# A change to a kernel

A Trainium2 kernel in raw Bass. Each change is traced through the code before it is run; then its result is given, and at the end why.

## The inputs

From the reference program:

~~~python
D_MODEL = 1024
BATCH = 1
SEQ = 512
DEPTH = 2
GRID_W = 64
N_MEM = 256
EPS = 1e-6
POOL_WIDTH = D_MODEL // 2
POOL_GROUPS = 4
POOL_GROUP_W = POOL_WIDTH // POOL_GROUPS
POOL_WINDOWS = (2, 4, 8, 16)
MLA_HEADS = 8
MLA_NOPE = 64
MLA_ROPE = 32
MLA_V = 64
MLA_QK = MLA_NOPE + MLA_ROPE
Q_LORA = D_MODEL // 4
KV_LORA = D_MODEL // 8
ROPE_THETA = 10000.0
Q_BLOCK = 128
W_IN_EVEN = POOL_WIDTH + Q_LORA + KV_LORA + MLA_ROPE
MIX_EVEN = POOL_WIDTH + MLA_HEADS * MLA_V
NA_HEADS = 16
NA_HEAD_DIM = 64
NA_KH = 8
NA_KW = 16
NA_WIDTH = NA_HEADS * NA_HEAD_DIM
MEM_HEADS = 4
MEM_HEAD_DIM = D_MODEL // MEM_HEADS
D_FF = 4 * D_MODEL
CTX_LEN = 256
N_RET_HEADS = 4
RET_HEAD_DIM = 128
N_GLA_HEADS = 4
GLA_KEY_DIM = 64
GLA_VAL_DIM = 128
GLA_GATE_RANK = 16
GLA_GATE_NORM = 16.0
D_FF_2 = 4 * D_MODEL
CHUNK = 64
ROPE_BASE = 10000.0
LN2 = 0.6931471805599453
RET_W = N_RET_HEADS * RET_HEAD_DIM
GLA_K = N_GLA_HEADS * GLA_KEY_DIM
GLA_V = N_GLA_HEADS * GLA_VAL_DIM
MIX_W = RET_W + GLA_V
def setup_inputs(seed=0):
    out = dict(first_inputs(seed))
    for name, value in second_inputs(seed + 1).items():
        if name != "x":
            out[name + "_2"] = value
    return out
def setup_inputs(seed=0):
    import zlib
    import numpy as np
    out = dict(_drawn_inputs(seed))
    spreads = {}
    factors = {'mix_norm_g': 4.163,
     'xattn_norm_g': 8.0,
     'mem_q_g': 8.0,
     'mem_tok_norm_g': 8.0,
     'mem_k_g': 8.0,
     'pool_scale': 4.696,
     'q_lora_g': 8.0,
     'kv_lora_g': 8.0,
     'mla_q_g': 8.0,
     'mla_k_g': 8.0,
     'na_q_g': 8.0,
     'na_k_g': 8.0,
     'na_rpb': 7.082,
     'ctx_2': 2.776,
     'norm1_g_2': 8.0,
     'gla_gate_b_2': 8.0,
     'gla_norm_g_2': 28.604,
     'norm2_g_2': 8.0,
     'final_g_2': 7.203}
    for name, (base, spread) in spreads.items():
        noise = np.random.default_rng([zlib.crc32(name.encode()), seed]).standard_normal(out[name].shape)
        drawn = base * np.exp(spread * noise) if base else spread * noise
        out[name] = jnp.asarray(drawn.astype(out[name].dtype))
    for name, factor in factors.items():
        out[name] = (out[name] * factor).astype(out[name].dtype)
    return out
~~~

## The kernel

This version passes the check below. Parts that the changes do not touch are left out, as marked.

~~~python
from contextlib import ExitStack
import concourse.bass as bass
import numpy as np
from concourse import mybir
F = mybir.dt.float32
R = mybir.dt.float32r
ALU = mybir.AluOpType
ACT = mybir.ActivationFunctionType
AX = mybir.AxisListType.X
EPS = 1e-6
S, C, D = 512, 256, 1024
NEG = -1.0e30
# ... lines 13 to 15 left out
TERMS = ((0, 0), (0, 1), (1, 0))
# ... lines 17 to 31 left out
class Issued:
    def __init__(self, eng, ins):
        self.eng, self.ins = eng, ins
    def then_inc(self, *label):
        g = self.eng
        g.n += 1
        if self.ins is not None:
            self.ins.then_inc(g.sem, 1)
        g.name(label, g.sem, g.n)
class Transfer:
    def __init__(self, eng, ins):
        self.eng, self.ins = eng, ins
    def then_inc(self, sem, *label):
        g = self.eng
        g.sent[id(sem)] = g.sent.get(id(sem), 0) + 16
        if self.ins is not None:
            self.ins.then_inc(sem, 16)
        g.name(label, sem, g.sent[id(sem)])
class Engine:
    def __init__(self, e, sem, counts):
        self.e, self.sem, self.counts, self.n, self.seen, self.sent = e, sem, counts, 0, {}, {}
    def name(self, label, sem, value):
        if label:
            assert self.counts.get(label, (sem, value))[1] == value, label
            if self.e is None:
                assert label not in self.counts, label
                self.counts[label] = (sem, value)
    def wait_ge(self, *label):
        if label and self.e is None:
            return
        sem, value = self.counts[label] if label else (self.sem, self.n)
        if self.seen.get(id(sem), 0) < value:
            self.seen[id(sem)] = value
            if self.e is not None:
                self.e.wait_ge(sem, value)
    def matmul(self, o, l, r, start, stop):
        return Issued(self, self.e and self.e.matmul(o, l, r, start=start, stop=stop, skip_group_check=True))
# ... lines 69 to 99 left out
        self.bank, self.ps, self.t0, self.n, self.opens = bank, ps, t0, n, opens
class Tile:
    def __init__(self, m, c0, views):
        self.m, self.c0, self.views = m, c0, views
class Use:
    def __init__(self, n, i, kc, ncols):
        self.n, self.i, self.kc, self.ncols = n, i, kc, ncols
        self.pairs, self.tiles = [], []
# ... lines 108 to 113 left out
def program(nc, A, out):
# ... lines 115 to 117 left out
    s_pe, s_act, s_dve, s_sp, s_pool = sem("pe_done"), sem("act_done"), sem("dve_done"), sem("sp_done"), sem("pool_done")
# ... lines 119 to 162 left out
    X = place([128, 8, S])
    YB = at[0]
    Y = place([128, 4096])
    CX = Y[:, 0:2048].rearrange("p (k t) -> p k t", k=8)
# ... lines 167 to 174 left out
    MOD = [place([128, 48, 2]) for _ in range(2)]
    GM = place([128, 4, 8])
# ... lines 177 to 179 left out
    RS = [place([128, S]) for _ in range(2)]
# ... lines 181 to 183 left out
    DYN = at[0]
    HR2 = place([128, 2, 8, S + C], R, DYN)
# ... lines 186 to 188 left out
    P = [ctx.enter_context(nc.psum_tensor(f"ps{i}", [128, 512], F)) for i in range(8)]
# ... lines 190 to 203 left out
    def feat(i, ms, segs, c0s=None):
# ... lines 205 to 220 left out
        u.segs = segs
# ... lines 222 to 231 left out
    def cols(w, c0s):
# ... lines 233 to 235 left out
    def mlp(w1, w2, segs):
        f1, f2 = {}, {}
# ... lines 238 to 246 left out
    U = Tiles()
    bl = cols(A["w_mem_kv"], range(0, 2048, 256))
    U.kvk = [feat(bl[b], two(b), ctx_only) for b in range(4)]
    U.kvv = [toks(bl[4 + b], [4, 5]) for b in range(4)]
    U.mix_out, U.mq, U.mo, U.ff = {}, {}, {}, {}
# ... lines 252 to 263 left out
        U.mix_out[l] = [feat(i, two(b), lat) for b, i in enumerate(cols(w, q4))]
        U.mq[l] = [feat(i, two(b), lat) for b, i in enumerate(cols(A["w_mem_q"][l], q4))]
        U.mo[l] = [feat(i, two(b), lat) for b, i in enumerate(cols(A["w_mem_o"][l], q4))]
        U.ff[l] = mlp(A["w_ff1"][l], A["w_ff2"][l], lat)
    U.rq, U.rk, U.rv, U.rg, U.gq, U.gk, U.kt, U.gv, U.gg, U.gd, U.out2, U.ff2 = ({} for _ in range(12))
    for l in range(2):
        segs = both if l == 0 else lat
        bl = cols(A["w_in_2"][l], [1536, 1792, 3072, 3328, 3360, 2304, 2048, 2560, 2816, 0, 256, 512, 768, 1024, 1280])
        U.rg[l] = [feat(bl[b], two(b), segs) for b in range(2)]
        U.gg[l] = [feat(bl[2 + b], two(b), segs) for b in range(2)]
        U.gd[l] = feat(bl[4], [0], both, [128])
        U.gk[l] = feat(bl[5], [0, 1], both)
        U.kt[l] = toks(bl[5], list(range(6)))
        U.gq[l] = feat(bl[6], [0, 1], segs)
        U.gv[l] = [toks(bl[7 + b], list(range(6))) for b in range(2)]
        U.rq[l] = [feat(bl[9 + b], two(b), segs) for b in range(2)]
        U.rk[l] = [feat(bl[11 + b], two(b), both) for b in range(2)]
        U.rv[l] = [toks(bl[13 + b], list(range(6))) for b in range(2)]
        setno[0] = 0
        U.out2[l] = [feat(i, two(b), segs) for b, i in enumerate(cols(A["w_out_2"][l], q4))]
        U.ff2[l] = mlp(A["w_mlp1_2"][l], A["w_mlp2_2"][l], segs)
    mod_steps = [s for s in range(32) if s % 4 != 1 or s < 5 or s > 21][:24]
    def whole(u):
        return ("mm", u.n, u.tiles[-1].m)
# ... lines 288 to 293 left out
        return ("mm", u.n, u.tiles[min(x | 1, len(u.tiles) - 1)].m)
# ... lines 295 to 308 left out
    E0.R, E0.U, E0.U2 = [ar([128, S + 32]) for _ in range(4)], ar([128, S + 32]), ar([128, S + 32])
# ... lines 310 to 412 left out
    def gla_banks(l):
        seq, work = [], gla_work(l)
        for u in gla_units(l):
            if u[0] == "gate" and u[2] < 6:
                seq.append(("gx", u[1], u[2]))
            elif u[0] == "gate" and u[2] < 9:
                seq += [("gend", u[1], i) for i in two(u[2] - 6)]
            elif u[0] in ("cum", "kv"):
                seq += [(*u, z) for z in range(2)]
            elif u[0] == "work":
                d, y = u[1:]
                seq += [("inside", d, x) for x in ((0, 1) if y == 0 else (y + 1,)) if x < len(work)] + [("gout", d, y)]
            elif u[0] == "sum" and u[1] < len(gla_sums(l)):
                seq.append(u)
        return {u: 4 + x % 4 for x, u in enumerate(seq)}
# ... lines 428 to 437 left out
    def tensor(pe):
        free = {b: [] for b in range(8)}
        def opening(b):
            for label in free[b]:
                pe.wait_ge(*label)
        def weights(u):
            pe.wait_ge("lo", u.i, 1)
            hl = HL[u.i % 2]
            return [hl[:, a, :].rearrange("p (k n) -> p k n", k=u.kc) for a in range(2)]
        def feature(u, x, ready_k):
            wv = weights(u)
            for pair in u.pairs:
                for kk in range(u.kc):
                    for label in ready_k(kk):
                        pe.wait_ge(*label)
                    for t in pair:
                        for (a, b) in TERMS:
                            first, last = kk == 0 and (a, b) == (0, 0), kk == u.kc - 1 and (a, b) == (1, 0)
                            for v in t.views:
                                if first and v.opens:
                                    opening(v.bank)
                                ins = pe.matmul(v.ps, wv[a][:, kk, t.c0:t.c0 + 128], x[:, b, kk, v.t0:v.t0 + v.n],
                                                first and v.opens, last)
                            if last:
                                ins.then_inc("mm", u.n, t.m)
# ... lines 463 to 468 stand in the diff
                v = t.views[0]
                for kk in range(8):
                    for label in ready_k(kk):
                        pe.wait_ge(*label)
                    for (a, b) in TERMS:
                        first, last = kk == 0 and (a, b) == (0, 0), kk == 7 and (a, b) == (1, 0)
                        if first and v.opens:
                            opening(v.bank)
                        ins = pe.matmul(v.ps, x[:, b, kk, 128 * t.m:128 * t.m + 128], wv[a][:, kk, :], first, last)
                ins.then_inc("mm", u.n, t.m)
                free[v.bank] = ([] if v.opens else free[v.bank]) + [("ev", u.n, t.m, 0)]
        def square_sum(key, bank, n, ks, buf, count=8):
            for k in ks:
                if k == 0:
                    opening(bank)
                pe.wait_ge("square", key, k)
                pe.matmul(P[bank][:, 0:n], cst("ones"), buf[k % 2][:, 0:n], k == 0, k == count - 1).then_inc(
                    "sumsq", key, k)
            free[bank] = [("rs", key)]
        def last_sums(key, segs):
            for s, n in enumerate(segs):
                opening(6 + s)
                pe.wait_ge("added", (key, s), 5)
                pe.matmul(P[6 + s][:, 0:n], cst("ones"), RS[s][:, 0:n], True, False)
            for s, n in enumerate(segs):
                for k in (6, 7):
                    pe.wait_ge("square", (key, s), k)
                    pe.matmul(P[6 + s][:, 0:n], cst("ones"), (SQ, TMP)[s][k % 2][:, 0:n], False, k == 7).then_inc("sumsq", (key, s), k)
                free[6 + s] = [("eb" if key in ("xat0", "xat1") else "rs", (key, s))]
        def head_sum(key, bank, ones_, n, rows_, bufs):
            opening(bank)
            for j, b in enumerate(bufs):
                pe.wait_ge("hsq", key, j)
                pe.matmul(P[bank][0:rows_, 0:n], ones_, SQ[b][0:rows_, 0:n], j == 0, j == len(bufs) - 1).then_inc(
                    "hss", key, j)
            free[bank] = [("rs", key)]
        def attention(key, nh, nk, scores, sc_ready, sbanks, tbanks, vw, vm, dst, sb, pt, prep):
# ... lines 506 to 519 left out
            for h in range(-1, nh + 1):
                for q in range(4):
                    if h + 1 < nh:
                        for label in sc_ready(h + 1):
                            pe.wait_ge(*label)
# ... lines 525 to 547 left out
        def project_out(us, x, ready_k, key=None, segs=()):
            for u in us:
                feature(u, x, ready_k)
            if key is not None:
                last_sums(key, segs)
        def feed_forward(ff, tiles, x, ready_k, key, segs, l=None):
            f1, f2 = ff
            step = [0]
            def modulate():
# ... lines 557 to 563 left out
                for m in range(2):
                    for c in range(2):
                        ins = pe.matmul(P[7][:, 2 * m + c:2 * m + c + 1], tiles.ACC[b % 2][:, c, 128 * m:128 * m + 128],
                                        cst("ones", 128, 1), True, True)
# ... lines 568 to 573 stand in the diff
                        last_sums(f"ff{l}", segs)
                    modulate()
            up(0)
            for j in range(8):
                if j < 7:
                    up(j + 1)
                for u in f2[j]:
                    feature(u, tiles.HID[j % 2], lambda kk: [("hidden", key, j, kk, si) for si in range(len(segs))])
# ... lines 582 to 584 left out
        def normed(key, streams=1):
            return lambda kk: [("nlo", key, kk, s) for s in range(streams)]
# ... lines 587 to 594 left out
        square_sum(("mem", 0), 6, C, range(8), SQ)
        pe.wait_ge("x_in", 3)
        for b in range(4):
            feature(U.kvk[b], HR2, normed("mem"))
# ... lines 599 to 605 left out
            if b > 0:
                head_sum(("mk", b - 1), 6, cst("ones"), C, 128, (0, 1))
        for b in range(4):
            tokens(U.kvv[b], HR2, normed("mem"))
            if b == 0:
                head_sum(("mk", 3), 6, cst("ones"), C, 128, (0, 1))
            square_sum(("mix0", 0), 7, S, two(b), SQ)
        feature(U.mla_kv, HR1, normed("mix0"))
        feature(U.mla_q, HR1, normed("mix0"))
        head_sum("kvl", 7, cst("ones"), S, 128, (0,))
        feature(U.pool[0], HR1, normed("mix0"))
# ... lines 617 to 620 left out
        free[7] = [("krt",)]
        feature(U.pool[1], HR1, normed("mix0"))
# ... lines 623 to 636 left out
        for x, (kind, n) in enumerate(latent):
# ... lines 638 to 642 left out
            else:
                for kk in range(2):
# ... lines 645 to 651 left out
        free[6] = [("rs", "mlar")]
# ... lines 653 to 748 left out
        for b in range(4):
            tokens(U.na_v[b], HR1, normed("mix1"))
# ... lines 751 to 780 left out
        def neighbour_values(h):
# ... lines 782 to 785 left out
            for q in range(4):
                for c0, t0, n in [(128 * q, 128 * q + 64, 128)] if q < 3 else [(384, 448, 64), (448, 0, 64)]:
                    for z in range(2):
                        ins = pe.matmul(P[bk][r0:r0 + 64, t0:t0 + n], O1.V[:, (q + z) % 4, 64 * h:64 * h + 64],
                                        O1.PT[h % 2][:, z, c0:c0 + n], q == 0 and z == 0, t0 == 0 and z == 1)
# ... lines 791 to 802 left out
        project_out(U.mix_out[1], O1.M, lambda kk: [("ol", "na", 2 * kk), ("ol", "na", 2 * kk + 1)])
        memory_attention(1)
        pe.wait_ge("ctx_in", 1)
        for k in range(8):
            bk = k % 4
            opening(bk)
            for i in range(2):
                ins = pe.transpose(P[bk][:, 128 * i:128 * i + 128], CIN[i][:, 128 * k:128 * k + 128], cst("ident"))
            ins.then_inc("ctxT", k)
# ... lines 812 to 818 stand in the diff
                opening(bk)
                for k in range(4):
                    kk = 4 * part + k
                    pe.wait_ge("nlo", "fin", kk, 0)
# ... lines 823 to 829 stand in the diff
            src = (H.Q if m < 4 else H.K)[:, m % 4, 0:S]
            bk = 6 + m % 2
            u = (U.rq if m < 4 else U.rk)[l][(m % 4) // 2]
            opening(bk)
            pe.wait_ge("ev", u.n, m % 4, 0)
# ... lines 835 to 842 stand in the diff
        feature(U.gq[l], HR2, x)
        for u in U.gv[l]:
            tokens(u, HR2, x)
        for b, u in enumerate(U.rq[l] + U.rk[l]):
            feature(u, HR2, x)
# ... lines 848 to 850 left out
        for b, u in enumerate(U.rv[l]):
            tokens(u, HR2, x)
# ... lines 853 to 863 left out
        def key_scores(y):
            h, i, q0, n, first, last = tasks[y]
# ... lines 866 to 871 left out
        def values(y):
            h, i, q0, n, first, last = tasks[y]
            ob = out_bank(l, h, int(q0 > 0))
            if first:
                opening(ob)
            pe.wait_ge("decayed", l, y)
            pe.matmul(P[ob][:, 0:n], H.V[:, i, 128 * h:128 * h + 128], SQ[y % 2][:, 0:n], first, last).then_inc("rpv", l, y)
            if last:
                free[ob] = [("fcopy", l, h, int(q0 > 0))]
        def ret(u):
# ... lines 882 to 894 left out
            elif u[0] == "var":
# ... lines 896 to 899 left out
                pe.matmul(P[bk][:, 0:n], cst("ones"), RS[z][:, 0:n], True, True).then_inc("sumsq", ("fin", l, h, z), 0)
# ... lines 901 to 962 left out
        def gla(u):
# ... lines 964 to 992 left out
            elif u[0] == "sum" and u[1] < len(gla_sums(l)):
# ... lines 994 to 997 left out
                pe.matmul(P[bk][:, 0:segs[z][1]], cst("ones"), H.KS[x % 2][:, 0:segs[z][1]], True, True).then_inc(
                    "sumsq", ("gla", l), x)
# ... lines 1000 to 1003 left out
        project_out(U.out2[l], HR2, lambda kk: [("clo", l, kk, z) for z in range(len(segs))], f"n2_{l}", [n for _, n in segs])
        feed_forward(U.ff2[l], FF2, HR2, normed(f"n2_{l}", len(segs)), "n1_1" if l == 0 else "fin", [n for _, n in segs])
    def scalar(act):
# ... lines 1007 to 1019 left out
        def start(u):
            convert(u.i + 1)
        def square(j, src, n, rows_, label, *after):
# ... lines 1023 to 1026 left out
            act.activation(SQ[j][0:rows_, 0:n], src, ACT.Square).then_inc(*label)
        def squares_of(key, bufs, src, n, ks, after):
            for k in ks:
                if bufs is SQ:
                    square(k % 2, src[:, k, :], n, 128, ("square", key, k), after(k))
                    sq_free[k % 2] = ("sumsq", key, k)
                else:
                    if k >= 2:
                        act.wait_ge("sumsq", key, k - 2)
                    act.wait_ge(*after(k))
                    act.activation(bufs[k % 2][:, 0:n], src[:, k, :], ACT.Square).then_inc("square", key, k)
        def square_of(key, s, src, n, k, after):
            if k == 0:
                act.wait_ge(*rs_free[s])
                o = RS[s]
# ... lines 1042 to 1048 left out
            act.activation(o[:, 0:n], src[:, k, :], ACT.Square).then_inc("square", (key, s), k)
            if k == 0:
                rs_free[s] = ("added", (key, s), 5)
            elif s == 0 and k > 5:
                sq_free[k % 2] = ("sumsq", (key, s), k)
        def roots(items, inv_n):
            for (key, ps, rows_, r, label) in items:
                if rs_free[r] is not None:
                    act.wait_ge(*rs_free[r])
                act.wait_ge(*label)
                act.activation(RS[r][0:rows_, 0:ps.shape[-1]], ps, ACT.Ln, bias=EP[0:rows_, 0:1], scale=inv_n).then_inc(
                    "ln", key)
            for (key, ps, rows_, r, label) in items:
# ... lines 1062 to 1074 stand in the diff
                        act.activation(blocked(o), by_columns(v), ACT.Copy).then_inc("nhi", key, k, s)
                    elif sh is None:
                        act.activation(o, v, ACT.Copy).then_inc("nhi", key, k, s)
                    else:
                        act.activation(o, v, ACT.Identity, bias=sh(k)).then_inc("nhi", key, k, s)
            for s in range(len(streams)):
                rs_free[s] = ("nlo", key, 7, s)
# ... lines 1082 to 1085 left out
        def head_root(key, ps, r, inv_n, last, free):
            roots([(key, ps, 128, r, ("hss", key, last))], inv_n)
            rs_free[r] = free
        def scaled_root(key, ps, r, free):
            act.wait_ge(*rs_free[r])
            act.wait_ge("mean", key)
            act.activation(RS[r][:, :], ps, ACT.Ln).then_inc("ln", key)
            act.wait_ge("ln", key)
            act.activation(RS[r][:, :], RS[r][:, :], ACT.Exp, scale=-0.5).then_inc("guess", key)
            rs_free[r] = free
        def raise_tile(key, gain, k, after, cols=None):
            act.wait_ge(*after)
            if cols is None:
                act.activation(HR1[:, 0, k, :], X[:, k, :], ACT.Copy, scale=vec(gain, k)).then_inc("nhi", key, k, 0)
            else:
                v = TMP[k % 2][:, :]
                if k >= 2:
                    act.wait_ge("nlo", key, k - 2, 0)
                act.activation(v, X[:, k, :], ACT.Copy, scale=vec(gain, k)).then_inc("nv", key, k, 0)
                act.wait_ge("nv", key, k, 0)
                act.activation(blocked(HR1[:, 0, k, :]), cols(v), ACT.Copy).then_inc("nhi", key, k, 0)
# ... lines 1107 to 1145 left out
        def project_out(us, key, streams, gain=None):
# ... lines 1147 to 1151 left out
                            raise_tile(key, gain, m, ("ev", u.n, m, 0))
                        square_of(key, s, dst, n, m, ("ev", u.n, m, s))
        def feed_forward(ff, tiles, nkey, key, segs, streams, l=None):
            f1, f2 = ff
            at_t = [0]
            def up_late(j):
                for u in f1[j]:
# ... lines 1159 to 1162 left out
                    for x, t in enumerate(u.tiles):
                        act.wait_ge("ev", u.n, t.m, 0)
                        act.activation(TMP[x][:, :], TMP[x][:, :], ACT.Square).then_inc("sqr", key, j, t.m, 0)
                        if j >= 2:
                            act.wait_ge(*whole(f2[j - 2][1]))
                        act.wait_ge("sqr", key, j, t.m, 0)
                        act.activation(tiles.HID[j % 2][:, 0, t.m, :], TMP[x][:, :], ACT.Copy).then_inc("hidden_hi", key, j, t.m, 0)
            def up(j):
                if l is not None:
                    return up_late(j)
                for u in f1[j]:
                    start(u)
                    for t in u.tiles:
                        for z, v in enumerate(t.views):
# ... lines 1177 to 1186 left out
                            if j >= 2:
                                act.wait_ge(*whole(f2[j - 2][1]))
# ... lines 1189 to 1209 left out
        for k in range(0, 8, 2):
            act.wait_ge("memT", k)
            act.activation(K0.MT[:, k, :], P[k % 4][:, 0:C], ACT.Copy).then_inc("memT_out", k)
# ... lines 1213 to 1244 left out
        act.activation(E0.KR[64:96, :], u.tiles[1].views[0].ps[96:128, :], ACT.Copy).then_inc("ev", u.n, 7, 0)
# ... lines 1246 to 1260 left out
        for x, (kind, n) in enumerate(latent):
            ps = P[latent_banks[x % 6]][:, :]
            act.wait_ge("pk" if kind == "k" else "pq", n)
            act.wait_ge(*(("psum", x - 4) if x >= 4 else ("hss", "ql", 1) if x < 2 else ("nlo", "mix0", 7, 0)))
# ... lines 1265 to 1308 left out
        def memory_attention(l):
# ... lines 1310 to 1314 left out
                act.activation(MA.Q[:, 2 * b, :], u.tiles[0].views[0].ps, ACT.Copy).then_inc("ev", u.n, 2 * b, 0)
# ... lines 1316 to 1319 left out
            act.wait_ge(*whole(U.mq[l][3]))
# ... lines 1321 to 1325 left out
            project_out(U.mo[l], f"ff{l}", [(X, S)], f"ff_g{l}")
            feed_forward(U.ff[l], FF1, f"ff{l}", "mix1" if l == 0 else "n1_0", [S], [(X, S)], l)
        memory_attention(0)
        for b, u in enumerate(U.na_qk):
# ... lines 1330 to 1334 left out
                act.activation(O1.Q[:, m, 0:448], u.tiles[0].views[0].ps[:, 64:512], ACT.Copy).then_inc("ev", u.n, m, 0)
            else:
                act.activation(O1.K[:, m - 8, :], u.tiles[0].views[0].ps, ACT.Copy).then_inc("ev", u.n, m, 0)
            for m in two(b):
                head_squares(("na", m), (m % 2,), [(O1.Q if m < 8 else O1.K)[:, m % 8, :]], S, [("ev", u.n, m, 0)])
            if b == 0:
                roots([(("mix1", 0), P[6][:, :], 128, 0, ("sumsq", ("mix1", 0), 7))], 1.0 / D)
# ... lines 1342 to 1356 left out
        act.wait_ge(*whole(U.na_v[3]))
# ... lines 1358 to 1376 left out
        project_out(U.mix_out[1], "xat1", [(X, S)], "xat_g1")
        memory_attention(1)
        for k in range(0, 8, 2):
            act.wait_ge("ctxT", k)
            act.wait_ge("pv", ("xat", 1), 3, 1)
            act.activation(CX[:, k, :], P[k % 4][:, 0:C], ACT.Copy).then_inc("ctxT_out", k)
        squares_of(("n1_0", 1), TMP, CX, C, range(8), lambda k: ("ctxT_out", k))
        for l in range(2):
            hybrid_scalar(act, l, start, square, sq_free, rs_free, roots, norm, project_out, feed_forward)
        roots([(("fin", 0), P[6][:, :], 128, 0, ("sumsq", ("fin", 0), 7))], 1.0 / D)
        for i in range(4):
            act.wait_ge("outT", i, 0)
            act.activation(OT[i][:, 0:512], P[2 * (i % 2)][:, :], ACT.Copy).then_inc("out_part", i, 0)
# ... lines 1390 to 1396 stand in the diff
                for t in u.tiles:
                    act.wait_ge(*ready(u, t))
                    for z, v in enumerate(t.views):
                        act.activation(dst[:, t.m, v.t0:v.t0 + v.n], v.ps, ACT.Silu).then_inc("ev", u.n, t.m, z)
# ... lines 1401 to 1434 left out
        def ret(u):
            if u[0] == "factors":
                h = u[1]
                for y, (c0, c1) in enumerate(RANGES):
                    act.wait_ge("decay_log", l, h, y)
                    act.activation(H.CT[:, c0:c1], H.CT[:, c0:c1], ACT.Exp).then_inc("decay", l, h, y)
# ... lines 1441 to 1446 left out
            elif u[0] == "mean":
# ... lines 1448 to 1452 left out
                act.activation(RS[z][:, 0:n], TMP[z][:, 0:n], ACT.Square).then_inc("square", ("fin", l, h, z), 0)
            elif u[0] == "var":
# ... lines 1455 to 1457 left out
                roots([(("fin", l, h, z), P[bk][:, 0:n], 128, z, ("sumsq", ("fin", l, h, z), 0))], 1.0 / 128)
        gb, work, sums = gla_banks(l), gla_work(l), gla_sums(l)
        def gla(u):
# ... lines 1461 to 1474 left out
            elif u[0] == "cum":
                d, j = u[1:]
                act.wait_ge(*whole(U.rv[l][1]))
# ... lines 1478 to 1485 left out
            elif u[0] == "sum":
# ... lines 1487 to 1495 left out
                if 0 < x <= len(sums):
# ... lines 1497 to 1500 left out
                    act.wait_ge("sumsq", ("gla", l), y)
# ... lines 1502 to 1508 left out
            if u == ("work", 1, len(work) - 1):
                act.wait_ge("gout", l, 1, *work[-1])
                for k in range(4):
                    for z, (t0, n) in enumerate(segs):
                        act.wait_ge("fdone", l, k, z)
                        act.activation(HR2[:, 0, k, t0:t0 + n], H.Q[:, k, t0:t0 + n], ACT.Copy).then_inc("chi", l, k, z)
        def gla_high(x):
# ... lines 1516 to 1518 left out
            act.activation(HR2[:, 0, 4 + h, t0:t0 + n], H.MG[:, h, t0:t0 + n], ACT.Copy, scale=-1.0).then_inc("chi", l, 4 + h, z)
        for mixer, u in mixed_units(l):
            (ret if mixer == "ret" else gla)(u)
        gla_high(len(sums) - 1)
        for z in range(2):
            sq_free[z], rs_free[z] = ("rpv", l, len(tasks) - 1), ("fdone", l, 3, len(segs) - 1)
# ... lines 1525 to 1531 stand in the diff
        done = [-1]
        def convert(upto):
            while done[0] < min(upto, len(blocks) - 1):
                done[0] += 1
# ... lines 1536 to 1541 left out
        def start(u):
            convert(u.i + 1)
# ... lines 1544 to 1552 left out
                dve.wait_ge()
                dve.tensor_tensor(ps, ps, r, ALU.mult).then_inc()
                dve.wait_ge()
                dve.scalar_tensor_tensor(r, ps, 1.5, r, ALU.add, ALU.mult).then_inc("rs", key)
# ... lines 1557 to 1572 stand in the diff
                    dve.tensor_tensor(lo, v, hi.bitcast(F), ALU.subtract).then_inc("nlo", key, k, s)
                else:
# ... lines 1575 to 1581 stand in the diff
                    "nv", key, k, s)
                if x > 0:
                    low(x - 1)
            low(len(seq) - 1)
        def head_norm(key, ps, r, inv_n, srcs, gains):
            newton([(key, ps, RS[r][:, 0:ps.shape[-1]])], inv_n)
            dve.wait_ge("rs", key)
            for j, (s, g) in enumerate(zip(srcs, gains)):
                dve.scalar_tensor_tensor(s, s, g, RS[r][:, 0:ps.shape[-1]], ALU.mult, ALU.mult).then_inc("hn", key, j)
        def scaled_begin(key, ps, inv_n, extra, last):
            dve.wait_ge("hss", key, last)
            dve.scalar_tensor_tensor(ps, ps, inv_n, extra, ALU.mult, ALU.add).then_inc("mean", key)
        def scaled_end(key, ps, r, srcs, gains):
            newton_end([(key, ps, RS[r][:, :])])
            dve.wait_ge("rs", key)
            for j, (s, g) in enumerate(zip(srcs, gains)):
                dve.scalar_tensor_tensor(s, s, g, RS[r][:, :], ALU.mult, ALU.mult).then_inc("hn", key, j)
        def lower_tile(key, gain, k, cols=None):
            o, h = HR1[:, 1, k, :], HR1[:, 0, k, :].bitcast(F)
            dve.wait_ge("nhi", key, k, 0)
            if cols is None:
                dve.scalar_tensor_tensor(o, X[:, k, :], vec(gain, k), h, ALU.mult, ALU.subtract).then_inc("nlo", key, k, 0)
            else:
                dve.tensor_tensor(blocked(o), cols(TMP[k % 2][:, :]), blocked(h), ALU.subtract).then_inc("nlo", key, k, 0)
        def attention(key, nh, nk, sbanks, scale, bias, vm, dst, out_hr, sb, prep, biased_by=None):
# ... lines 1607 to 1648 left out
        def add_to(u, streams, after=None, gain=None):
# ... lines 1650 to 1656 left out
                        dve.tensor_tensor(dst, v.ps, dst, ALU.add).then_inc("ev", u.n, t.m, z)
                    else:
                        dve.scalar_tensor_tensor(dst, v.ps, gain(t.m, z), dst, ALU.mult, ALU.add).then_inc("ev", u.n, t.m, z)
        def project_out(us, streams, gain=None, after=None, key=None, norm_gain=None):
# ... lines 1661 to 1666 left out
        def feed_forward(ff, tiles, key, streams, l=None, gain=None):
            f1, f2 = ff
            step = [0]
            at_t = [0]
            def modulate():
# ... lines 1672 to 1683 left out
                if l is not None and s in mod_steps:
                    s = mod_steps.index(s)
                    wv = tiles.ADA[s % 2][:, :].rearrange("p (k n) -> p k n", k=8)
# ... lines 1687 to 1689 left out
                    for kk in range(8):
                        for c in range(2):
# ... lines 1692 to 1694 left out
                            else:
                                dve.wait_ge(*(("macc0", l, s, c) if kk == 1 else ("maccp", l, s, kk - 1, c)))
                                ins = dve.scalar_tensor_tensor(o, w, x, o, ALU.mult, ALU.add)
                                if kk < 7:
                                    ins.then_inc("maccp", l, s, kk, c)
                                else:
                                    ins.then_inc("macc", l, s, c)
            def up(j):
                for u in f1[j]:
                    start(u)
                    first = l is not None and u is f1[0][0]
# ... lines 1706 to 1708 left out
                    if l is not None:
                        for x, t in enumerate(u.tiles):
# ... lines 1711 to 1714 left out
                            dve.scalar_tensor_tensor(TMP[x][:, :], t.views[0].ps, 0.0, RS[0][:, :], ALU.max, ALU.mult).then_inc(
# ... lines 1716 to 1745 left out
        for k in range(1, 8, 2):
            dve.wait_ge("memT", k)
            dve.tensor_copy(K0.MT[:, k, :], P[k % 4][:, 0:C]).then_inc("memT_out", k)
# ... lines 1749 to 1770 left out
                dve.tensor_copy(memK[:, t.m, :], t.views[0].ps).then_inc("ev", u.n, t.m, 0)
# ... lines 1772 to 1783 left out
                    dve.tensor_copy(memV[:, t.m - 4, 256 * b:256 * b + 256], t.views[0].ps).then_inc("ev", u.n, t.m, 0)
# ... lines 1785 to 1790 left out
        dve.tensor_copy(E0.CKV[:, :], u.tiles[0].views[0].ps).then_inc("ev", u.n, 6, 0)
# ... lines 1792 to 1795 left out
            dve.tensor_copy(E0.CQ[:, t.m - 4, :], t.views[0].ps).then_inc("ev", u.n, t.m, 0)
# ... lines 1797 to 1865 left out
        project_out(U.mix_out[0], [(X, S)], key="xat0", norm_gain="xat_g0")
        def memory_attention(l):
# ... lines 1868 to 1874 left out
            for b, u in enumerate(U.mq[l]):
                start(u)
                dve.wait_ge(*ready(u, u.tiles[1]))
                dve.tensor_copy(MA.Q[:, 2 * b + 1, :], u.tiles[1].views[0].ps).then_inc("ev", u.n, 2 * b + 1, 0)
                if b == 0:
                    dve.wait_ge("sumsq", (f"xat{l}", 0), 7)
                    dve.tensor_scalar(TMP[0][:, :], P[6][:, :], EPS / D, EPS * EPS, ALU.mult, ALU.add).then_inc("eb", (f"xat{l}", 0))
# ... lines 1882 to 1902 left out
                dve.tensor_copy(O1.Q[:, m, 0:448], u.tiles[1].views[0].ps[:, 64:512]).then_inc("ev", u.n, m, 0)
            else:
                dve.tensor_copy(O1.K[:, m - 8, :], u.tiles[1].views[0].ps).then_inc("ev", u.n, m, 0)
# ... lines 1906 to 1938 left out
        dve.wait_ge(*whole(U.na_v[3]))
# ... lines 1940 to 1966 left out
        project_out(U.mix_out[1], [(X, S)], key="xat1", norm_gain="xat_g1")
        memory_attention(1)
        for k in range(1, 8, 2):
            dve.wait_ge("ctxT", k)
            dve.wait_ge("pv", ("xat", 1), 3, 1)
            dve.tensor_copy(CX[:, k, :], P[k % 4][:, 0:C]).then_inc("ctxT_out", k)
        for l in range(2):
            hybrid_vector(dve, l, start, newton, norm, project_out, feed_forward)
        newton([(("fin", 0), P[6][:, :], RS[0][:, :])], 1.0 / D)
        dve.wait_ge("rs", ("fin", 0))
        dve.wait_ge(*whole(U.ff2[1][1][7][1]))
        for k in range(8):
            dve.scalar_tensor_tensor(XN[:, k, :], X[:, k, :], vec("fin_g", k), RS[0][:, :], ALU.mult, ALU.mult).then_inc(
                "nlo", "fin", k, 0)
# ... lines 1981 to 1983 left out
    def hybrid_vector(dve, l, start, newton, norm, project_out, feed_forward):
        nkey, segs, tasks = f"n1_{l}", segs_of(l), ret_tasks(l)
        def modulation(which, name):
            dve.wait_ge("mod", l, 23)
            o = 24 * which
            for c in range(2):
                dve.scalar_tensor_tensor(GM[:, c, :], MOD[l][:, o + 8:o + 16, c], 1.0, vec(name, 0, 8), ALU.add, ALU.mult).then_inc(
# ... lines 1991 to 2003 left out
            dve.wait_ge("rs", key)
        hr_free = [whole(U.ff[1][1][7][1]) if l == 0 else whole(U.ff2[0][1][7][1])]
        modulation(0, f"n1_g{l}")
        if l == 0:
# ... lines 2008 to 2014 stand in the diff
            dve.wait_ge("rot", l, m)
            dve.tensor_tensor(v, P[6 + m % 2][:, :], H.CT[:, S:2 * S], ALU.mult).then_inc("rotv", l, m)
            dve.tensor_tensor(x, x, H.CT[:, 0:S], ALU.mult).then_inc()
            dve.wait_ge()
# ... lines 2019 to 2024 left out
                    dve.tensor_copy(dst[:, t.m, 256 * b:256 * b + 256], t.views[0].ps).then_inc("ev", u.n, t.m, 0)
        for u in U.rg[l] + U.gg[l]:
# ... lines 2027 to 2034 left out
                dve.tensor_copy(H.GK[:, t.m, v.t0:v.t0 + v.n], v.ps).then_inc("ev", u.n, t.m, z)
# ... lines 2036 to 2046 left out
                        dve.tensor_copy(H.K[:, t.m, v.t0:v.t0 + v.n], v.ps).then_inc("ev", u.n, t.m, z)
# ... lines 2048 to 2058 left out
        def part(h, c0, n):
            for y, (a, b) in enumerate(RANGES):
                if a < c0 + n and c0 < b:
                    dve.wait_ge("decay", l, h, y)
        def ret(u):
            if u[0] == "factors":
                h = u[1]
                lf, lb = LG[:, 8 * l + h:8 * l + h + 1], LG[:, 8 * l + 4 + h:8 * l + 5 + h]
                for y, (c0, c1) in enumerate(RANGES):
                    v, r = H.CT[:, c0:c1], H.DR[:, c0:c1]
# ... lines 2069 to 2072 left out
            elif u[0] == "task" and u[1] < len(tasks):
                y = u[1]
                h, i, q0, n, first, last = tasks[y]
# ... lines 2076 to 2111 left out
        dve.wait_ge(*whole(U.rv[l][1]))
# ... lines 2113 to 2188 left out
        def gla(u):
# ... lines 2190 to 2203 left out
            elif u[0] == "work":
# ... lines 2205 to 2212 left out
                if y + 1 == len(work) and d == 1:
                    gather(d, y)
                    for k in range(4):
                        for z, (t0, n) in enumerate(segs):
                            dve.wait_ge("chi", l, k, z)
                            dve.tensor_tensor(HR2[:, 1, k, t0:t0 + n], H.Q[:, k, t0:t0 + n],
                                              HR2[:, 0, k, t0:t0 + n].bitcast(F), ALU.subtract).then_inc("clo", l, k, z)
# ... lines 2220 to 2232 left out
        def gla_low(x):
# ... lines 2234 to 2236 left out
            dve.scalar_tensor_tensor(HR2[:, 1, 4 + h, t0:t0 + n], H.MG[:, h, t0:t0 + n], -1.0,
                                     HR2[:, 0, 4 + h, t0:t0 + n].bitcast(F), ALU.mult, ALU.subtract).then_inc("clo", l, 4 + h, z)
        for mixer, u in mixed_units(l):
            (ret if mixer == "ret" else gla)(u)
        gla_low(len(sums) - 1)
        streams = [(X, S), (CX, C)][:len(segs)]
# ... lines 2243 to 2249 stand in the diff
            for k in range(1, 6):
                for s, n in enumerate(segs):
                    if k == 1:
                        pl.wait_ge("square", (key, s), 0)
# ... lines 2254 to 2256 left out
                    pl.tensor_tensor(RS[s][:, 0:n], RS[s][:, 0:n], (SQ, TMP)[s][k % 2][:, 0:n], ALU.add).then_inc(
                        "added", (key, s), k)
        pl.wait_ge(*whole(U.kvv[3]))
# ... lines 2260 to 2285 left out
        for l in range(2):
# ... lines 2287 to 2310 left out
            pl.wait_ge(*whole(U.mo[l][0]))
# ... lines 2312 to 2316 left out
        for l in range(2):
# ... lines 2318 to 2321 left out
            if l == 0:
                pl.wait_ge("nv", f"n1_{l}", 7, 1)
                pl.dma_start(A["c_away"].rearrange("p (k t) -> p k t", k=8), CX).then_inc(s_caway, "c_away", l)
            away = A["gates_away"].rearrange("p (g k t) -> p g k t", g=2, k=4)
            for g, (us, src) in enumerate(((U.rg[l], H.Q), (U.gg[l], H.K))):
# ... lines 2327 to 2330 left out
                pl.dma_start(away[:, g, :, 0:nt], src[:, :, 0:nt]).then_inc(s_gaway[l][g], "gates_away", l, g)
# ... lines 2332 to 2347 left out
            if l == 0:
# ... lines 2349 to 2351 left out
                pl.dma_start(CX, A["c_away"].rearrange("p (k t) -> p k t", k=8)).then_inc(s_cback, "c_back", l)
            add_squares(f"n2_{l}", [n for _, n in segs])
            add_squares("n1_1" if l == 0 else "fin", [n for _, n in segs])
    def sync(sp):
        done = [-1]
        def stream(upto):
            while done[0] < min(upto, len(blocks) - 1):
                done[0] += 1
                i = done[0]
                src, kc, n = blocks[i]
                if i >= 2:
                    sp.wait_ge("lo", i - 2, 1)
                sp.dma_start(STG[i % 2][:, 0:kc * n].rearrange("p (k n) -> p k n", k=kc), src).then_inc(s_stage[i % 2], "landed", i)
# ... lines 2365 to 2381 left out
        sp.wait_ge(*whole(U.kvv[3]))
# ... lines 2383 to 2391 left out
        sp.wait_ge(*whole(U.pool[1]))
        for y, r in enumerate((64, 96, 0, 32)):
            src = E0.KRR[64:96, :].rearrange("p (a t) -> p a t", a=1).broadcast_to([32, 4, S])
# ... lines 2395 to 2401 left out
        sp.wait_ge(*whole(U.ff[0][1][7][1]))
        sp.dma_start(O1.MASK[:, :], A["namask"]).then_inc(s_mask, "mask_in")
        sp.wait_ge("bounce", 12)
        for h in range(16):
# ... lines 2406 to 2409 left out
            for part in range(2):
                src = bass.AP(b.tensor, 128 + 64 * 465 * h + 224 - 8 * part, [[3689, 8], [464, 8], [1, 264]])
# ... lines 2412 to 2417 left out
        sp.wait_ge(*whole(U.ff[1][1][7][1]))
        for i in range(2):
            sp.dma_start(CIN[i][:, :], A["ctx_2"][0, 128 * i:128 * i + 128, :]).then_inc(s_ctx, "ctx_in", i)
        for l in range(2):
            if l == 1:
                before(U.ff2[0][1][7][1])
                sp.wait_ge(*whole(U.ff2[0][1][7][1]))
# ... lines 2425 to 2489 left out
    cl, key = (i // 64 * 8 + i % 8)[:, None], np.arange(256) // 64 * 8 + np.arange(256) % 8
# ... lines 2491 to 2522 left out
    for n, src in two.items():
# ... lines 2524 to 2568 left out
~~~

## The check

Each version is built for the chip and then run in the instruction-level simulator with its race detector on. The run must end, and the outputs must be finite and agree with the reference within bounds. A version can fail by a data race, a semaphore race, a deadlock, NaN or inf, wrong values, a read of memory that it has not written, or a refusal by the build. The simulator fills memory that was never written with NaN and refuses most reads of bytes that still belong to an earlier tile.

## Change 1, to the kernel above

~~~diff
--- before.py
+++ after.py
@@ -463,6 +463,26 @@
                 for t in pair:
                     for z, v in enumerate(t.views):
                         free[v.bank] = ([] if v.opens else free[v.bank]) + [("ev", u.n, t.m, z)]
+        def by_stream(us, x, key):
+            for s in range(2):
+                for u in us:
+                    wv = weights(u)
+                    for kk in range(u.kc):
+                        pe.wait_ge("nlo", key, kk, s)
+                        for t in u.tiles:
+                            v = t.views[s]
+                            for (a, b) in TERMS:
+                                first, last = kk == 0 and (a, b) == (0, 0), kk == u.kc - 1 and (a, b) == (1, 0)
+                                if first and v.opens:
+                                    opening(v.bank)
+                                ins = pe.matmul(v.ps, wv[a][:, kk, t.c0:t.c0 + 128], x[:, b, kk, v.t0:v.t0 + v.n],
+                                                first and v.opens, last)
+                            if last and s == 1:
+                                ins.then_inc("mm", u.n, t.m)
+            for u in us:
+                for t in u.tiles:
+                    for z, v in enumerate(t.views):
+                        free[v.bank] = ([] if v.opens else free[v.bank]) + [("ev", u.n, t.m, z)]
         def tokens(u, x, ready_k):
             wv = weights(u)
             for t in u.tiles:
@@ -568,6 +588,8 @@
                 ins.then_inc("mps", l, b)
                 free[7] = [("mod", l, b)]
             def up(j):
+                if j == 0 and len(segs) == 2:
+                    return by_stream(f1[0], x, "n2_0")
                 for u in f1[j]:
                     feature(u, x, ready_k)
                     if l is not None and u is f1[0][0]:
@@ -812,7 +834,7 @@
             free[bk] = [("ctxT_out", k)]
         square_sum(("n1_0", 1), 7, C, range(8), TMP)
         for l in range(2):
-            hybrid_tensor(pe, l, feature, tokens, square_sum, opening, free, normed, project_out, feed_forward)
+            hybrid_tensor(pe, l, feature, by_stream, tokens, square_sum, opening, free, normed, project_out, feed_forward)
         for i in range(4):
             for part in range(2):
                 bk = 2 * (i % 2) + part
@@ -823,7 +845,7 @@
                     ins = pe.transpose(P[bk][:, 128 * k:128 * k + 128], XN[:, kk, 128 * i:128 * i + 128], cst("ident"))
                 ins.then_inc("outT", i, part)
                 free[bk] = [("out_part", i, part)]
-    def hybrid_tensor(pe, l, feature, tokens, square_sum, opening, free, normed, project_out, feed_forward):
+    def hybrid_tensor(pe, l, feature, by_stream, tokens, square_sum, opening, free, normed, project_out, feed_forward):
         nkey, segs, tasks = f"n1_{l}", segs_of(l), ret_tasks(l)
         x = normed(nkey, 2)
         def turn(m):
@@ -835,8 +857,10 @@
             pe.wait_ge("ret_rope", l)
             pe.matmul(P[bk][:, :], cst("perm2d"), src, True, True).then_inc("rot", l, m)
             free[bk] = [("rotv", l, m)]
-        for u in U.rg[l] + U.gg[l]:
-            feature(u, HR2, x)
+        if l == 0:
+            by_stream(U.rg[l], HR2, nkey)
+        for u in (U.gg[l] if l == 0 else U.rg[l] + U.gg[l]):
+            feature(u, HR2, normed(nkey, len(segs)))
         feature(U.gd[l], HR2, x)
         feature(U.gk[l], HR2, x)
         tokens(U.kt[l], HR2, x)
@@ -1062,13 +1086,16 @@
                 act.wait_ge("ln", key)
                 o = RS[r][0:rows_, 0:ps.shape[-1]]
                 act.activation(o, o, ACT.Exp, scale=-0.5).then_inc("guess", key)
-        def norm(key, streams, hr, hr_free, cols=None):
-            roots([((key, s), ps[:, 0:n], 128, s, ("sumsq", (key, s), 7)) for s, (ps, n, t0, sh) in enumerate(streams)], 1.0 / D)
+        def norm(key, streams, hr, hr_free, cols=None, between=None):
+            for s, (ps, n, t0, sh) in enumerate(streams):
+                roots([((key, s), ps[:, 0:n], 128, s, ("sumsq", (key, s), 7))], 1.0 / D)
             for label in hr_free:
                 act.wait_ge(*label)
-            for k in range(8):
-                for s, (ps, n, t0, sh) in enumerate(streams):
-                    j = (k * len(streams) + s) % 2
+            for s, (ps, n, t0, sh) in enumerate(streams):
+                if s == 1:
+                    start(between)
+                for k in range(8):
+                    j = k % 2
                     act.wait_ge("nv", key, k, s)
                     o, v = hr[:, 0, k, t0:t0 + n], TMP[j][:, 0:n]
                     if cols is not None:
@@ -1390,7 +1417,8 @@
     def hybrid_scalar(act, l, start, square, sq_free, rs_free, roots, norm, project_out, feed_forward):
         nkey, segs, tasks = f"n1_{l}", segs_of(l), ret_tasks(l)
         hr_free = [whole(U.ff[1][1][7][1]) if l == 0 else whole(U.ff2[0][1][7][1])]
-        norm(nkey, [(P[6], S, 0, lambda k: MOD[l][:, k, 0:1]), (P[7], C, S, lambda k: MOD[l][:, k, 1:2])], HR2, hr_free)
+        norm(nkey, [(P[6], S, 0, lambda k: MOD[l][:, k, 0:1]), (P[7], C, S, lambda k: MOD[l][:, k, 1:2])], HR2, hr_free,
+             None, U.rg[l][0])
         for us, dst in ((U.rg[l], H.Q), (U.gg[l], H.K)):
             for u in us:
                 start(u)
@@ -1525,7 +1553,7 @@
         streams = [(X, S), (CX, C)][:len(segs)]
         project_out(U.out2[l], f"n2_{l}", streams)
         norm(f"n2_{l}", [(P[6 + s], n, (0, S)[s], lambda k, s=s: MOD[l][:, 24 + k, s:s + 1]) for s, (_, n) in enumerate(streams)],
-             HR2, [whole(U.out2[l][3])])
+             HR2, [whole(U.out2[l][3])], None, U.ff2[l][0][0][0])
         feed_forward(U.ff2[l], FF2, f"n2_{l}", "n1_1" if l == 0 else "fin", [n for _, n in segs], streams)
     RANGES = ((640, 1152), (256, 640), (1152, 1408), (0, 256))
     def vector(dve):
@@ -1557,16 +1585,16 @@
         def newton(items, inv_n):
             newton_begin(items, inv_n)
             newton_end(items)
-        def norm(key, streams, hr, lo_free=(), cols=None):
-            newton([((key, s), ps[:, 0:n], RS[s][:, 0:n]) for s, (ps, n, t0, src, g, sh) in enumerate(streams)], 1.0 / D)
-            seq = [(k, s) for k in range(8) for s in range(len(streams))]
-            for label in lo_free:
-                dve.wait_ge(*label)
+        def norm(key, streams, hr, lo_free=(), cols=None, between=None):
+            seq = [(k, s) for s in range(len(streams)) for k in range(8)]
             def low(x):
                 k, s = seq[x]
                 ps, n, t0, src, g, sh = streams[s]
                 v, hi, lo = TMP[x % 2][:, 0:n], hr[:, 0, k, t0:t0 + n], hr[:, 1, k, t0:t0 + n]
                 dve.wait_ge("nhi", key, k, s)
+                if x == 0:
+                    for label in lo_free:
+                        dve.wait_ge(*label)
                 if cols is not None:
                     dve.tensor_tensor(blocked(lo), by_columns(v), blocked(hi.bitcast(F)), ALU.subtract).then_inc("nlo", key, k, s)
                 elif sh is None:
@@ -1575,7 +1603,13 @@
                     dve.scalar_tensor_tensor(lo, v, sh(k), hi.bitcast(F), ALU.add, ALU.subtract).then_inc("nlo", key, k, s)
             for x, (k, s) in enumerate(seq):
                 ps, n, t0, src, g, sh = streams[s]
+                if (k, s) == (0, 1):
+                    start(between)
+                if k == 0:
+                    newton([((key, s), ps[:, 0:n], RS[s][:, 0:n])], 1.0 / D)
                 dve.wait_ge("rs", (key, s))
+                if x == 0 and len(streams) > 1:
+                    dve.wait_ge("sumsq", (key, 1), 7)
                 if x >= 2:
                     dve.wait_ge("nlo", key, *seq[x - 2])
                 dve.scalar_tensor_tensor(TMP[x % 2][:, 0:n], src[:, k, :], g(k), RS[s][:, 0:n], ALU.mult, ALU.mult).then_inc(
@@ -2008,7 +2042,7 @@
             dve.wait_ge("ctxT_out", 6)
             dve.wait_ge("ctxT_out", 7)
         norm(nkey, [(P[6], S, 0, X, lambda k: GM[:, 0, k:k + 1], lambda k: MOD[l][:, k, 0:1]),
-                    (P[7], C, S, CX, lambda k: GM[:, 1, k:k + 1], lambda k: MOD[l][:, k, 1:2])], HR2, hr_free)
+                    (P[7], C, S, CX, lambda k: GM[:, 1, k:k + 1], lambda k: MOD[l][:, k, 1:2])], HR2, hr_free, None, U.rg[l][0])
         def turned(m):
             x = (H.Q if m < 4 else H.K)[:, m % 4, 0:S]
             v = TMP[m % 2][:, :]
@@ -2243,7 +2277,7 @@
         project_out(U.out2[l], streams, lambda m, z: MOD[l][:, 16 + m, z:z + 1], lambda m, z: (("x_back", "c_back")[z], l))
         modulation(1, f"n2_g{l}")
         norm(f"n2_{l}", [(P[6 + s], n, (0, S)[s], src, lambda k, s=s: GM[:, s, k:k + 1], lambda k, s=s: MOD[l][:, 24 + k, s:s + 1])
-                         for s, (src, n) in enumerate(streams)], HR2, [whole(U.out2[l][3])])
+                         for s, (src, n) in enumerate(streams)], HR2, [whole(U.out2[l][3])], None, U.ff2[l][0][0][0])
         feed_forward(U.ff2[l], FF2, "n1_1" if l == 0 else "fin", streams, None, lambda m, z: MOD[l][:, 40 + m, z:z + 1])
     def gpsimd(pl):
         def add_squares(key, segs):
~~~

### Trace

1. The diff, in order.
- `by_stream` on PE: stream outermost, then units; it touches the units' PSUM banks, HL slots, `mm`, `free`.
- `up(0)` uses it on `f1[0]` when there are two segments.
- The `hybrid_tensor` call and signature gain an argument.
- `U.rg[0]` goes through `by_stream`; the other gate units wait on `len(segs)` streams.
- Scalar `norm`: roots per stream, stream-major loop, `start(between)` at s = 1, `j = k % 2`.
- Scalar callers pass `U.rg[l][0]` or `U.ff2[l][0][0][0]`.
- Vector `norm`: stream-major `seq`, `lo_free` moved into `low(0)`, newton per stream, `start(between)`, a new `sumsq` wait.
- Vector callers pass the same units.

2. `by_stream` signals. With s = 0 no `mm` is raised. With s = 1, kk = 7, term (1,0), each tile raises `mm` once, on the last matmul of its second view. PE matmuls complete in program order (the Trainium skill, TensorE page), so `mm` covers the s = 0 view too. One `mm` per tile, as in `feature`; labels come from the dry run, so the counts follow.

3. Does a start flag clear another view's sums? The flag is `first and v.opens`. For s = 1, kk = 0, tile 0 opens its bank; if tile 1 shares that bank with `opens` false, its first matmul finds clear bits and overwrites. The PSUM page states that a start clears the whole bank's bits and later groups in disjoint columns then overwrite. Within a unit the tile order equals that of `feature` for a two-tile pair. Between units the question is whether u0 and u1 own different banks. The allocator lines (205 to 231, 238 to 246) are left out. Printed uses show consecutive units overlapping with banks 6 and 7 kept for sums, which fits two sets of three banks (512 + 512 + 2 × 256 columns). Nothing printed shows a shared set.

4. Are both weight blocks resident? `weights(u)` waits on `("lo", u.i, 1)`; slots are `u.i % 2`. For rg, blocks R and R+1 take the two slots. Block R+2 goes into R's slot, and the scalar engine reaches it only at `start(U.rg[l][1])`, after u0's tiles have been evacuated, which needs u0's `mm` at s = 1. By then PE has finished with R. The same holds for `f1[0]`.

5. Can PE stall the norm? PE at s = 0 needs `lo` of R+1. Block R is converted by the previous unit's `start`. R+1 is converted by `start(between)`, on the scalar engine after the eight `nhi` of stream 0, and on the vector engine at x = 8. The vector engine at that point has issued `nv` for x = 0 to 7 and `low` for 0 to 6; `low(7)` is still pending. The scalar engine needs only `nv` 7,0 to reach its `start`, so the high half arrives. R+1's slot was held by R-1, the last unit of the previous phase, whose matmuls do not depend on this norm. Then newton for stream 1 needs `guess`, which the scalar engine issued before either loop. No cycle among these three engines.

6. Must the staged block R+1 have landed? SP's `stream` waits `("lo", i-2, 1)`, so R+1 needs R-1, already converted. Whether SP sits in some other wait before that DMA is in left-out lines 2425 to 2489. A wait there on `nv` 7,0 would be met before `start(between)`; one on stream 1 would not. No printed line shows the latter.

7. TMP slots. Vector uses x % 2 with x = 8s + k, so x % 2 = k % 2; scalar uses j = k % 2. They agree at x = 0, 7, 8 and 15. Rewriting waits on `("nlo", key, *seq[x-2])`; at x = 8 that is (6, 0), at x = 9 it is (7, 0), whose `low(7)` was issued after x = 8. That order holds.

8. Stream 1's squares live in TMP, since `(SQ, TMP)[s]` and `squares_of(("n1_0", 1), TMP, ...)`. Formerly newton on both streams before x = 0 protected them. Now only stream 0's newton precedes. The new `dve.wait_ge("sumsq", (key, 1), 7)` at x = 0 replaces that: PE's k = 7 sum follows its k = 6 sum and the RS[1] sum, which itself waited on `added` 5, so Pool's TMP reads are over too. Closed.

9. `lo_free` moved to `low(0)`. The first `nv` writes TMP before those labels are awaited. Could an earlier TMP reader be live? ACT's copies from TMP precede its `guess` in a strict FIFO, and newton waits on `guess`; the vector engine's own reads are closed by newton's bare `dve.wait_ge()` and the wait on `rs`. The first write into HR2 low still follows the labels, and the high write has its own waits.

10. RS and banks 6 and 7. `roots` for s = 1 waits `rs_free[1]` and `sumsq` of stream 1, as before. Newton for stream 1 works in P[7] later; the next PE use goes through `opening`, with `free[7]` holding `("rs", (key, 1))`. `rs_free[s]` afterwards names `nlo` 7,s, which follows the last read of RS[s].

11. Layer 1 gates. `feature(u, HR2, normed(nkey, 1))` reads columns 0 to 511 only, since segs is `lat`, so only stream 0 is needed while the vector engine writes columns 512 to 767. Could the earlier `mm` let H.Q be written too soon? ACT writes H.Q after its own norm, where it waited `nv` 7,1. `gd` and later units still use `x = normed(nkey, 2)`.

12. Hard-coded `"n2_0"` meets the only two-segment `feed_forward`, l = 0. Late layers pass `[S]` and keep the old path. Single-stream norms never reach `start(None)`, because s = 1 does not occur.

13. Weighing: no printed line gives a failure. The riskiest new access is the vector write to TMP at x = 0 while stream 1's squares may be live, closed by the `sumsq` wait. Residual doubt is SP's order in unseen lines and the bank sets. The forecast is a pass.

Verdict before the run: it passes the check (chance of passing: 77 in 100).

### Result

The version passed the check. It also gave the right result on a Trainium2 chip.

## Why change 1 passed

A near version failed with a data race:

~~~text
RaceCondition: Single-core race (core 0)
WRITE(t18_66) without proper synchronization with prior op READ(t18_66) which is PE instruction #6745, but this WRITE is only synchronized with PE instructions through #6744.
Prior Instruction I-8149 :  PE Matmult wait:S[act_done]>=931 out=[dt.float32@ps7_set:[[512, 128], [1, 256]]] in=[dt.float32@t18_66_set:[[512, 128], [1, 256]], dt.float32@t7_55_set+128:[[1360, 128], [1, 128]]] start_tensor_calc=False stop_tensor_calc=False tile_size=(128, 128) tile_position=(0, 0)  update:S[pe_done]++1
[cut]
~~~

From that version to this one:

~~~diff
--- before.py
+++ after.py
@@ -1609,4 +1609,6 @@
                     newton([((key, s), ps[:, 0:n], RS[s][:, 0:n])], 1.0 / D)
                 dve.wait_ge("rs", (key, s))
+                if x == 0 and len(streams) > 1:
+                    dve.wait_ge("sumsq", (key, 1), 7)
                 if x >= 2:
                     dve.wait_ge("nlo", key, *seq[x - 2])
~~~

The weak place is the first `"nv"` write in the vector `norm`. It writes `TMP[0]`, and stream 1's squares pass through `TMP` on their way to bank 7. Before the change, `newton` ran over both streams ahead of the loop, so the vector engine had waited for stream 1's root, and through it for `("sumsq", (key, 1), 7)`. The change runs `newton` for stream 0 only before x = 0, which drops that order.

`dve.wait_ge("sumsq", (key, 1), 7)` at `x == 0 and len(streams) > 1` restores it. PE finishes matmuls in program order, so the k = 7 sum also covers the k = 6 read of `TMP[0]`.

The near version lacks exactly these two lines. Its message names a PE matmul reading 256 columns of `t18_66` into `ps7`, neither first nor last of its group, with the writer ordered only through #6744. That is likely the k = 6 sum of `("n1_0", 1)`: ACT's square of k = 7 waits for `"sumsq"` of k - 2 = 5, and ACT's later `"guess"` for stream 0 carries that order and no more. The message does not name the writer.

The deciding rule is the checker's, from the message: a write must be ordered behind the earlier read. The PE completion order is from the TensorE skill page.

The trace in hindsight. The forecast was right. Step 8 decided it: it saw that stream 1's squares are in `TMP`, that `newton` over both streams had protected them, and that the new `"sumsq"` wait replaces it. Step 3's "two sets of three banks" was a guess, because the allocator lines are left out, and step 6 left the order of the sync queue open; the passing run, with a right result on the chip, shows neither stopped or corrupted this version. Step 8's remark on `"added"` 5 concerns the keys summed by `last_sums`; for `("n1_0", 1)` the printed `square_sum` feeds all eight squares to PE.

To carry over. When a normalisation over two streams is reordered so that only the first stream's statistics precede the loop, check which scratch buffers the second stream's statistics still read, and that a wait on their last reader comes before the first write to that scratch.
